# A change to a kernel

A Trainium2 kernel in raw Bass. Each change is traced through the code before it is run; then its result is given, and at the end why.

## The inputs

From the reference program:

~~~python
D_MODEL = 1024
BATCH = 1
SEQ = 512
DEPTH = 2
MIX_WIDTH = D_MODEL
PLE_DIM = 256
QBLOCK = 128
EPS = 1e-6
W_A = MIX_WIDTH // 4
POOL_WINDOWS = (2, 4, 8, 16)
N_POOL_GROUPS = 4
POOL_GC = W_A // N_POOL_GROUPS
W_B = MIX_WIDTH - W_A
DV_B = 128
H_B = W_B // DV_B
DK_B = DV_B // 2
B_ROT = DK_B // 4
ROPE_THETA = 500000.0
W_C = MIX_WIDTH // 2
DV_C = 128
H_C = W_C // DV_C
D_NOPE = 128
D_ROPE = 64
DQK_C = D_NOPE + D_ROPE
Q_LORA = 256
KV_LORA = 128
MLA_THETA = 10000.0
W_D = MIX_WIDTH - W_C
DK_D = 128
DV_D = 128
H_D = W_D // DV_D
CONV_K = 4
CHUNK = 64
CONV_CH = H_D * (2 * DK_D + DV_D)
EVEN_WIDTHS = (W_A, W_A, 2 * H_B * DK_B, 2 * H_B * DK_B, H_B * DV_B, W_B)
ODD_WIDTHS = (Q_LORA, KV_LORA, D_ROPE, W_C, CONV_CH, H_D, H_D, W_D)
N_MIXERS = 2
N_META = 16
BLOCK = 128
NEG_INF = -1e30
FOX_HEADS = 16
FOX_HEAD_DIM = D_MODEL // FOX_HEADS
FOX_IN = 3 * D_MODEL + FOX_HEADS
FOX_FORGET_BIAS = 2.0
HG_HEADS = 8
HG_KEY_DIM = 128
HG_VAL_DIM = D_MODEL // HG_HEADS
TOP_K = 2
def setup_inputs(seed=0):
    out = dict(first_inputs(seed))
    for name, value in second_inputs(seed + 1).items():
        if name != "x":
            out[name + "_2"] = value
    return out
def setup_inputs(seed=0):
    import zlib
    import numpy as np
    out = dict(_drawn_inputs(seed))
    spreads = {}
    factors = {'ev_pool_scale': 7.374,
     'ev_q_norm': 5.483,
     'ev_k_norm': 5.06,
     'ev_subln': 4.211,
     'od_q_a_norm': 8.0,
     'od_kv_a_norm': 8.0,
     'od_q_norm': 8.0,
     'od_k_norm': 8.0,
     'od_a_log': 2.766,
     'od_o_norm': 7.001,
     'meta_tokens_2': 3.446,
     'fox_norm_2': 6.846,
     'fox_b_f_2': 4.09,
     'fox_q_norm_2': 6.543,
     'fox_k_norm_2': 8.0,
     'hg_norm_2': 5.93,
     'hg_b_f_2': 29.049,
     'hg_lb_logits_2': 4.099,
     'hg_o_norm_2': 8.0,
     'moe_norm_2': 3.715,
     'moe_b_grp_2': 8.0,
     'moe_b_rt_2': 5.928}
    for name, (base, spread) in spreads.items():
        noise = np.random.default_rng([zlib.crc32(name.encode()), seed]).standard_normal(out[name].shape)
        drawn = base * np.exp(spread * noise) if base else spread * noise
        out[name] = jnp.asarray(drawn.astype(out[name].dtype))
    for name, factor in factors.items():
        out[name] = (out[name] * factor).astype(out[name].dtype)
    return out
~~~

## The kernel

This version passes the check below. Parts that the changes do not touch are left out, as marked.

~~~python
import math
import concourse.bass as bass
import numpy as np
from concourse import mybir
from collections import namedtuple
from contextlib import ExitStack
F32 = mybir.dt.float32
I32 = mybir.dt.int32
ALU = mybir.AluOpType
ACT = mybir.ActivationFunctionType
AX = mybir.AxisListType
P = 128
D = 1024
KD = D // P
SEQ, META = 512, 16
# ... lines 16 to 19 left out
XT = [1, 2, 3, 4]
# ... lines 21 to 25 left out
DQK = DNOPE + DROPE
HD = 4
FH, FD = 16, 64
HG = 8
NEXP, GROUPS, EPG, DFF = 32, 4, 8, 512
ROWS = 64
# ... lines 32 to 34 left out
def host_constants():
# ... lines 36 to 46 left out
    pairs = lambda b: (j[:, None] // (2 * b) == j[None, :] // (2 * b)) & (j[:, None] // b % 2 == 0) & (j[None, :] // b % 2 == 1)
# ... lines 48 to 57 left out
    c["steps"] = np.tile(ROWS * np.arange(1, 9, dtype=np.float64), (P, 1))
# ... lines 59 to 63 left out
    at, out = {}, []
    n = 0
    for k, v in c.items():
        at[k] = (n, v.shape[1])
# ... lines 68 to 73 left out
    def up(self, step=1):
        self.count += step
        return self.sem, step
    def at(self, n):
        return self.sem, self.base + n
    def last(self):
        return self.at(self.count)
class Program:
# ... lines 82 to 86 left out
        self.hT = sb("hidden_T", [P, KD, TOKENS])
# ... lines 88 to 94 left out
        self.arena = sb("arena", [P, self.arena_cols])
        self.psum = ctx.enter_context(nc.psum_tensor("psum", [P, 8, 512], F32))
        self.top = 0
        self.stop = 0
        self.chunks, self.slots, self.turns, self.earlier = [], [], [], []
# ... lines 100 to 106 left out
    def sig(self, *names):
        out = []
        for n in names:
            if n not in self.signals:
                self.signals[n] = Signal(self.sem(n))
            s = self.signals[n]
            s.base += s.count
            s.count = 0
            out.append(s)
        return out if len(out) > 1 else out[0]
# ... lines 117 to 119 left out
    def gain(self, n):
        return self.gains[:, n * KD:(n + 1) * KD]
    def take(self, *shape):
        n = int(np.prod(shape))
        ap = self.arena[:, self.top:self.top + n]
        self.top += n
        assert self.top <= self.arena_cols, (self.top, self.arena_cols)
        if len(shape) == 2:
            ap = ap.rearrange("p (a b) -> p a b", a=shape[0])
        if len(shape) == 3:
            ap = ap.rearrange("p (a b c) -> p a b c", a=shape[0], b=shape[1])
        return ap
# ... lines 132 to 134 left out
        earlier = [i for i in range(n) if self.slots[i] == slot]
# ... lines 136 to 143 left out
    def weights(self, n):
        _, k, w = self.chunks[n]
        return self.ring[:, self.slots[n], 0:k * w].rearrange("p (k w) -> p k w", k=k)
    def weights_wait(self, pe, n):
        pe.wait_ge(self.ring_in[self.slots[n]], 16 * self.turns[n])
    def chunk_used(self, n, signal):
        self.used[n] = (signal.sem, signal.base + signal.count)
    def feed(self, sp, upto):
        upto = min(upto, len(self.chunks))
        while self.fed < upto:
            n = self.fed
            src, k, w = self.chunks[n]
            if self.earlier[n] is not None:
                sp.wait_ge(*self.used[self.earlier[n]])
            at = 0
            for part in src if isinstance(src, list) else [src]:
                cols = part.shape[-1]
                sp.dma_start(self.weights(n)[:, :, at:at + cols], part.rearrange("(k p) w -> p k w", p=P)).then_inc(self.ring_in[self.slots[n]], 16)
                at += cols
            self.fed += 1
def row_of_all(ap1d, n):
    return ap1d.rearrange("(a n) -> a n", a=1).to_broadcast([P, n])
def stage_load_norm(g, gain, ring_upto):
# ... lines 167 to 181 left out
    sq, rows = g.take(2, D), g.take(4, D)
# ... lines 183 to 271 left out
    g.top = mark
# ... lines 273 to 275 left out
    rows = g.a["y_rows"][(NEXP - 2) * ROWS:].rearrange("(p n) (two c) -> p (n two) c", p=P, c=512)
    sp.dma_start(rows, zeros.to_broadcast([P, (OVER + 2) * ROWS // P * 2, 512])).then_inc(*g.y_rows_zeroed.up(16))
def zero_result_rows(g, sp):
    rows = g.a["y_rows"][0:(NEXP - 2) * ROWS].rearrange("(p n) c -> p (n c)", p=P).rearrange("p (m c) -> p m c", c=384)
# ... lines 280 to 282 left out
def inverse_root(g, pool, out, sums, scale, chain, done, times=None):
# ... lines 284 to 294 left out
        last = nc.tensor.matmul(out, l, r, start=i == 0, stop=i == len(left) - 1)
# ... lines 296 to 299 left out
    for _ in range(times):
# ... lines 301 to 319 left out
def stage_out(g, tiles, chunks, ring_upto, src=None, scratch=None, ahead=None):
# ... lines 321 to 326 left out
    grid = lambda ap, a: ap.rearrange("p (a b) -> p a b", a=a)
    flat_T, flat_S, flat_first, flat_few = scratch or (g.take(4 * 2048), g.take(8 * 512), g.take(1024), g.take(512 if leading else 0))
    T = [grid(flat_T[:, 2048 * n:2048 * n + 2048], 4) for n in range(4)]
    S = [[grid(flat_S[:, 512 * (4 * p + n):512 * (4 * p + n) + 512], 4) for n in range(4)] for p in range(2)]
    first = grid(flat_first, 2)
    if leading:
        few, part = grid(flat_few[:, 0:256], KD), grid(flat_few[:, 256:512], 2)
    pairs = [(1, 2), (3, 4)]
    rows = [row_blocks(src, pair) for pair in pairs]
    cols = weight_blocks(g, chunks)
    bank = lambda n: g.psum[:, n, :]
# ... lines 338 to 340 left out
    at = {job: i + 1 for i, job in enumerate(order)}
# ... lines 342 to 346 left out
    with nc.Block() as block:
        @block.tensor
        def _(pe):
# ... lines 350 to 377 left out
            g.weights_wait(pe, chunks[0])
# ... lines 379 to 382 left out
            g.weights_wait(pe, chunks[1])
# ... lines 384 to 402 left out
        def _(pool):
            if leading:
                nc.gpsimd.memset(few[:, :, META:], 0.0).then_inc(*padded.up())
                nc.gpsimd.tensor_copy(few[:, :, 0:META], g.hT[:, :, 0:META]).then_inc(*padded.up())
            for p in range(2):
                pool.wait_ge(*copied.at(p + 1))
                for i, half in ((0, 1), (1, 0), (1, 1)):
                    dst = out(p, i, half)
                    nc.gpsimd.tensor_tensor(dst, dst, first[:, p, :], ALU.add).then_inc(*shared.up())
        @block.scalar
        def _(act):
# ... lines 414 to 416 left out
            for p in range(2):
                act.wait_ge(*ready.at(at[1, p]))
                nc.scalar.activation(first[:, p, :], A(p), ACT.Copy).then_inc(*copied.up())
# ... lines 420 to 422 left out
        def _(dve):
# ... lines 424 to 451 left out
            def take(n, p):
                i, half = {2: (0, 0), 6: (0, 1), 5: (1, 1), 7: (1, 1), 3: (0, 1), 4: (1, 0)}[n]
                dve.wait_ge(*ready.at(at[n, p]))
                if n in (6, 4, 5):
                    dve.wait_ge(*shared.at(3 * p + {6: 1, 4: 2, 5: 3}[n]))
                if n == 3:
                    dve.wait_ge(*added.at(taken_at[6, p]))
                if n == 7:
                    dve.wait_ge(*added.at(taken_at[5, p]))
                dst = out(p, i, half)
                nc.vector.tensor_tensor(dst, dst, where[n](p), ALU.add).then_inc(*added.up())
            g.weights_wait(dve, chunks[0])
            g.weights_wait(dve, chunks[1])
# ... lines 465 to 468 left out
            if leading:
                for half in range(2):
                    dve.wait_ge(*gathered.at(3 + half))
                    dst = g.h[0:META, 0, 512 * half:512 * half + 512]
                    nc.vector.tensor_tensor(dst, dst, g.psum[0:META, 4 + 3 * half, :], ALU.add).then_inc(*led.up())
# ... lines 474 to 503 stand in the diff
    taken_at = {job: i + 1 for i, job in enumerate(takes)}
    sums = [(0, 0), (0, 1), (0, 2), (0, 3), (1, 0), (1, 1), (1, 2), (1, 3)]
    complete = {1: 4, 2: 5, 3: 7, 4: 8}
    with nc.Block() as block:
        @block.tensor
        def _(pe):
            def turn(kind, t):
                n = TILES[t][1]
                if kind == "norm":
                    pe.wait_ge(*scaled.at(nth[t] + 1))
                for half in range(2):
# ... lines 515 to 517 left out
                    for c in range(4 * half, 4 * half + 4):
                        src = rows[0:n, nth[t] % 2, c * P:(c + 1) * P] if kind == "norm" else g.h[0:n, t, c * P:(c + 1) * P]
                        last = nc.tensor.transpose(g.psum[:, 6 + half, (c % 4) * P:(c % 4) * P + n], src, g.c("identity")[0:n, 0:n])
                    last.then_inc(*transposed.up())
            def product(n, p):
                if n == 1:
                    pe.wait_ge(*moved.at(2 * turn_at["raw", pairs[p][0]] + 1))
                if n == 2:
                    pe.wait_ge(*moved.at(2 * turn_at["raw", pairs[p][0]] + 2))
# ... lines 527 to 550 left out
            def project(e):
                p, _, i, half = blocks[e]
                a = TILES[pairs[p][i]][0] - META
                if e >= 2:
                    pe.wait_ge(*multiplied.at(e - 1))
                w = g.weights(proj_chunk)
                products(nc, bank(4 + e % 2), [pT[:, k, a:a + P] for k in range(2)], [w[:, k, 512 * half:512 * half + 512] for k in range(2)]).then_inc(*proj_ready.up())
            for s in steps:
                if s == steps[-1]:
                    pe.wait_ge(*multiplied.at(len(blocks) - 1))
                    hold(g, bank(4 + len(blocks) % 2), 4)
                if s[0] == "turn":
                    turn(*s[1:])
                elif s[0] == "proj":
                    if s[1] == 0:
                        g.weights_wait(pe, proj_chunk)
                        pe.wait_ge(*p_in.at(16))
                    project(s[1])
                else:
                    if s == (1, 0):
                        g.weights_wait(pe, chunks[0])
                    product(*s)
                    if s == (4, 0):
# ... lines 574 to 583 stand in the diff
            def copy(p):
                act.wait_ge(*ready.at(at[1, p]))
                nc.scalar.activation(first[:, p, :], bank(p), ACT.Copy).then_inc(*copied.up())
            def sigmoid(e):
                p, n, i, half = blocks[e]
                if n == 2:
                    act.wait_ge(*ready.at(at[2, p]))
                    nc.scalar.activation(gates[:, e, :], bank(p), ACT.Sigmoid).then_inc(*gated.up())
                else:
                    act.wait_ge(*taken.at(taken_at[n, p]))
                    nc.scalar.activation(gates[:, e, :], gates[:, e, :], ACT.Sigmoid).then_inc(*gated.up())
            def square(t):
# ... lines 596 to 600 left out
                nc.scalar.activation(sq[0:n, :], g.h[0:n, t, :], ACT.Square, accum_out=ss[0:n, nth[t]:nth[t] + 1]).then_inc(*squared.up())
            def scale(t):
                n = TILES[t][1]
                act.wait_ge(*rooted.at(nth[t] + 1))
                if nth[t] >= 2:
                    act.wait_ge(*transposed.at(2 * turn_at["norm", (few + list(XT))[nth[t] - 2]] + 2))
                nc.scalar.activation(rows[0:n, nth[t] % 2, :], g.h[0:n, t, :], ACT.Copy, scale=rs[0:n, nth[t]:nth[t] + 1]).then_inc(*scaled.up())
            for t in few:
                square(t)
# ... lines 610 to 625 left out
            square(4)
            scale(4)
        @block.vector
        def _(dve):
            def move(kind, t):
                a, n = TILES[t]
                for half in range(2):
                    dve.wait_ge(*transposed.at(2 * turn_at[kind, t] + half + 1))
                    src = bank(6 + half).rearrange("p (c n) -> p c n", c=4)[:, :, 0:n]
                    dst = g.hT[:, 4 * half:4 * half + 4, a:a + n]
                    if kind == "norm":
                        nc.vector.tensor_tensor(dst, src, gain[:, 4 * half:4 * half + 4].unsqueeze(2).to_broadcast([P, 4, n]), ALU.mult).then_inc(*moved.up())
                    else:
                        nc.vector.tensor_copy(dst, src).then_inc(*moved.up())
            def row_sum(p, i):
                (a11, a12), (a21, a22) = row_blocks(g.hT, pairs[p])
                s = S[p]
                if i == 0:
                    dve.wait_ge(*moved.at(2 * turn_at["raw", pairs[p][1]] + 2))
# ... lines 645 to 648 left out
            def take(n, p):
                dve.wait_ge(*ready.at(at[n, p]))
                dve.wait_ge(*copied.at(p + 1))
                dst = value(p, {6: 3, 5: 7}.get(n, n))
                if n in (7, 3):
                    dve.wait_ge(*taken.at(taken_at[{7: 5, 3: 6}[n], p]))
# ... lines 655 to 662 stand in the diff
            row_sum(0, 1)
            move("raw", 3)
            move("raw", 4)
# ... lines 666 to 668 left out
            for t in few:
                move("norm", t)
            multiply(1)
            for p in range(2):
                for n in (6, 5, 7, 3, 4):
# ... lines 674 to 682 stand in the diff
        @block.gpsimd
        def _(pool):
            def root(t):
                n, i = TILES[t][1], nth[t]
                pool.wait_ge(*squared.at(i + 1))
                inverse_root(g, pool, rs[0:n, i:i + 1], ss[0:n, i:i + 1], 1.0 / D, chain, rooted)
            def add(e):
                p, _, i, half = blocks[e]
                pool.wait_ge(*multiplied.at(e + 1))
                dst = g.h[:, pairs[p][i], 512 * half:512 * half + 512]
                nc.gpsimd.tensor_tensor(dst, dst, gates[:, e, :], ALU.add).then_inc(*added.up())
# ... lines 694 to 698 left out
            g.weights_wait(pool, chunks[0])
            g.weights_wait(pool, chunks[1])
# ... lines 701 to 715 left out
    g.top = mark
def stage_even_in(g, chunks, ring_upto):
# ... lines 718 to 725 left out
    g.pooling = pooling = Pooling(g)
# ... lines 727 to 731 left out
    gain = g.take(2, 64)
    sq, qn = g.take(2, 384), g.take(2, 384)
# ... lines 734 to 737 left out
    S = [[g.take(4, P) for _ in range(4)] for _ in range(2)]
    rows = [row_blocks(g.hT, pair) for pair in PAIRS]
# ... lines 740 to 743 left out
    bank = lambda n: g.psum[:, n, 0:384]
# ... lines 745 to 762 left out
        r, half = C[n]
# ... lines 764 to 774 left out
    with nc.Block() as block:
# ... lines 776 to 873 left out
        def _(act):
            def square(i):
# ... lines 876 to 983 left out
            def take(m, n, p):
                dst = value(m, {6: 3, 5: 7}.get(n, n), p)
                dve.wait_ge(*ready.at(made_at[m, n, p]))
                dve.wait_ge(*copied.at(copied_at(m, p)))
                if n in (7, 3):
                    dve.wait_ge(*taken.at(taken_at(m, {7: 5, 3: 6}[n], p)))
                v.tensor_tensor(dst, dst, where[n](p), ALU.add).then_inc(*taken.up())
# ... lines 991 to 1071 left out
        def _(pool):
# ... lines 1073 to 1100 left out
            pooling.windows(pool)
    g.top = mark
def rotate(g, pool, x1, x2, cos, sin, tmp, groups, half, gchain, done):
# ... lines 1104 to 1106 left out
    if done.count:
        pool.wait_ge(*done.last())
# ... lines 1109 to 1115 left out
    op(x2, t[2], t[3], ALU.add).then_inc(*done.up())
class Pooling:
    def __init__(self, g):
        self.g = g
        self.loaded, self.zeroed, self.pooled, self.mixed, self.chain, self.done = g.sig(
            "pool_weights_loaded", "padding_zeroed", "pooled", "pool_product_ready", "gpsimd_step", "pool_gated")
# ... lines 1122 to 1127 stand in the diff
        sp.dma_start(self.scale, a["ev_pool_scale"].rearrange("a (n p) -> p (a n)", p=P), allow_slow_non_contiguous=True).then_inc(*self.loaded.up(16))
        first, width = self.g.const_at["pool"]
        sp.dma_start(self.factors, a["constants"][:, first:first + width].rearrange("p (n t) -> p n t", n=2)).then_inc(*self.loaded.up(16))
# ... lines 1131 to 1165 left out
            products(self.g.nc, self.g.psum[:, 5 + 2 * n, :], [self.wp[:, n, :]], [self.s[:, n, 0, 16:]]).then_inc(*self.mixed.up())
    def gate(self, dve):
        g = self.g
# ... lines 1169 to 1175 stand in the diff
    scored, peaked, expd, inverted, combined, turned, placed, mixed, taken, squared, rooted, rows_ready, rows_turned, rows_placed, chain, gchain, gated = g.sig(
# ... lines 1177 to 1182 stand in the diff
    free = pooling.factors.rearrange("p a n -> p (a n)")
    o, osq = [g.take(WB), free[:, 2 * DVB:2 * DVB + WB]], free[:, 0:2 * DVB].rearrange("p (a n) -> p a n", a=2)
    so = g.take(2, HB)
    jobs = [(t, h) for t in range(4) for h in range(HB)]
    N = len(jobs)
# ... lines 1188 to 1193 stand in the diff
            def scores(j):
                t, h = jobs[j]
                if j >= 2:
# ... lines 1197 to 1208 left out
            def values(j):
                t, h = jobs[j]
                pe.wait_ge(*placed.at(j + 1))
                if j >= 2:
                    pe.wait_ge(*taken.at(j - 1))
# ... lines 1214 to 1228 stand in the diff
                    turn(j - 3)
                if 4 <= j < N + 4:
                    if j == 4:
                        pe.wait_ge(*pooling.done.at(2))
                    values(j - 4)
                if j >= 14 and (j - 14) % HB in (0, 2):
# ... lines 1235 to 1242 stand in the diff
            for j in range(N + 6):
                if j < N:
                    t, h = jobs[j]
# ... lines 1246 to 1249 left out
                if 1 <= j < N + 1:
                    second = sc[:, (j - 1) % 4, 1, 0:cw(jobs[j - 1][0])]
                    act.wait_ge(*inverted.at(j))
                    nc.scalar.activation(second, second, ACT.Copy, scale=coef[:, (j - 1) % 4:(j - 1) % 4 + 1]).then_inc(*weighted.up())
# ... lines 1254 to 1268 left out
        def _(pool):
            for t in range(4):
                gate = hv(g.e_bg[:, t, :])
                nc.gpsimd.tensor_tensor(gate, gate, subln.unsqueeze(1).to_broadcast([P, HB, DVB]), ALU.mult).then_inc(*gated.up())
# ... lines 1273 to 1285 left out
        def _(dve):
# ... lines 1287 to 1300 left out
            def take(j):
                t, h = jobs[j]
                dve.wait_ge(*mixed.at(j + 1))
                if h == 0 and t >= 2:
                    dve.wait_ge(*rows_turned.at(2 * (t - 1)))
                v.tensor_scalar(o[t % 2][:, h * DVB:(h + 1) * DVB], mix_slot(j), inv[:, j % 6, 0:1], None, ALU.mult).then_inc(*taken.up())
# ... lines 1307 to 1310 left out
                dve.wait_ge(*chain.last())
                dve.wait_ge(*gated.at(t + 1))
                v.tensor_tensor(r, r, g.e_bg[:, t, :], ALU.mult).then_inc(*rows_ready.up())
# ... lines 1314 to 1323 stand in the diff
                    take(j - 5)
                if j >= 13 and (j - 13) % HB == 0 and j < N + 10:
                    finish_rows((j - 13) // HB)
                if j >= 15 and (j - 15) % HB in (0, 2):
                    place_rows((j - 15) // HB, (j - 15) % HB // 2)
    g.top = mark
def plan_odd(g):
    w = g.a["od_w_in"][0]
    chunks = [g.plan([w[:, 0:448], w[:, 2496:2504]], KD, 456)]
    chunks += [g.plan(w[:, 960 + 512 * n:1472 + 512 * n], KD, 512) for n in range(3)]
    chunks += [g.plan(w[:, 448:960], KD, 512), g.plan(w[:, 2504:3016], KD, 512)]
    up = [g.plan(g.a["od_w_uq"][0], 2, HC * DQK), g.plan(g.a["od_w_ukv"][0], 1, 1024)]
    out = [g.plan(g.a["od_w_out"][0][:, 512 * n:512 * n + 512], KD, 512) for n in range(2)]
    return chunks, up, out
def odd_layer(g, plans):
    chunks, up, out = plans
    g.top = 0
# ... lines 1341 to 1351 left out
    g.top = keep
    stage_delta(g, chunks[5], up[0], out[0] + 4)
    g.top = 0
    stage_out(g, XT, out, out[1] + 4)
def stage_odd_in(g, chunks, ring_upto):
# ... lines 1357 to 1366 left out
    sq = g.take(2, SEQ)
# ... lines 1368 to 1373 left out
    junk, low = g.take(4, 384), g.take(4, 384)
# ... lines 1375 to 1381 left out
    S = [[g.take(4, P) for _ in range(4)] for _ in range(2)]
# ... lines 1383 to 1392 left out
        r, half = C[n]
# ... lines 1394 to 1401 left out
    with nc.Block() as block:
        @block.tensor
        def _(pe):
# ... lines 1405 to 1411 left out
            def block_product(n, i):
                if n == 1:
                    if i % 2 == 0:
                        g.weights_wait(pe, chunks[1 + i // 2])
# ... lines 1416 to 1554 left out
        def _(pool):
# ... lines 1556 to 1570 left out
            pairs = low_ss.rearrange("p (t n) -> p n t", n=2)
# ... lines 1572 to 1594 left out
        def _(dve):
            v = nc.vector
            fl = lambda n: tmp[:, n, :].rearrange("p (t h) -> p t h", t=4)
            def gates(f):
# ... lines 1599 to 1624 left out
            def take(n, i):
                dst = spot({6: 3, 5: 7}.get(n, n), i)
                dve.wait_ge(*made.at(made_at[n, i]))
                dve.wait_ge(*copied.at(3 * i + 3))
                if n in (7, 3):
                    dve.wait_ge(*taken.at(taken_at({7: 5, 3: 6}[n], i)))
                v.tensor_tensor(dst, dst, where(n, i), ALU.add).then_inc(*taken.up())
# ... lines 1632 to 1684 left out
    g.top = mark
def stage_mla(g, up, gates, ring_upto):
# ... lines 1687 to 1696 left out
    scored, peaked, expd, map_turned, map_placed, mixed, rows_turned, rows_placed, inverted, taken, padded = g.sig(
        "scores_ready", "row_peaks", "probabilities", "maps_transposed", "first_map_placed",
        "mixed_ready", "rows_transposed", "rows_placed", "totals_inverted", "mixed_taken", "padding_zeroed")
    gain = [g.small[:, 320:512], g.take(DQK)]
# ... lines 1701 to 1703 left out
    sq = g.take(2, 2, DQK)
# ... lines 1705 to 1711 left out
    pT = g.o_low.rearrange("p t n -> p (t n)")[:, 0:1024].rearrange("p (a n) -> p a n", a=2)
# ... lines 1713 to 1716 left out
    pieces = {i: range(2 * i, 2 * i + 2) if i < 8 else range(3 * i - 8, 3 * i - 5) for i in range(12)}
    pieces[12], pieces[13] = range(28, 30), range(30, 32)
# ... lines 1719 to 1725 left out
    with nc.Block() as block:
# ... lines 1727 to 1853 left out
        def _(act):
            def square(i):
# ... lines 1856 to 1954 left out
            def take(j):
                t, h = jobs[j]
                dve.wait_ge(*mixed.at(j + 1))
                if h == 0 and t >= 2:
                    dve.wait_ge(*rows_turned.at(t - 1))
                w = total[:, j % 4:j % 4 + 1]
                v.reciprocal(w, w).then_inc(*inverted.up())
                dve.wait_ge(*inverted.last())
                v.scalar_tensor_tensor(o[:, t % 2, h * P:(h + 1) * P], value_bank(j), w, g.o_cgate[:, t, h * P:(h + 1) * P], ALU.mult, ALU.mult).then_inc(*taken.up())
# ... lines 1964 to 2014 left out
    g.top = mark
def stage_delta(g, gate_chunk, low_chunk, ring_upto):
# ... lines 2017 to 2027 left out
    mixed, started, outs, squared, rooted, normed, rows_turned, rows_placed = g.sig(
# ... lines 2029 to 2039 left out
    S, r, vn = (cut(shared, 512 * n, HD, P) for n in range(3))
# ... lines 2041 to 2052 left out
    blocks = lambda n, w: g.psum[:, n, 0:8 * w].rearrange("p (q w) -> p q w", q=8)
    eight = lambda x: slice(8 * x, 8 * x + 8)
    rows = lambda i: slice(32 * i, 32 * i + 32)
    bc = lambda ap: ap.unsqueeze(2).to_broadcast([P, HD, P])
    bank = lambda x, n: 2 * x + (n + 1) % 2
    other = lambda x, n: 2 * x + n % 2
    nth = lambda x, n: 2 * (n - 1) + x + 1
    half = lambda n, x: 2 * n + x + 1
# ... lines 2061 to 2064 left out
    with nc.Block() as block:
        @block.tensor
        def _(pe):
# ... lines 2068 to 2085 left out
            def first(x):
# ... lines 2087 to 2156 left out
            def update(n, x):
                if n == 0:
                    pe.wait_ge(*gate_out.at(3 + x))
                pe.wait_ge(*news.at(half(n, x)))
                for h in (2 * x, 2 * x + 1):
                    last = mm(H4(g.psum[:, 4 + x, :])[:, h % 2, :], kd[:, n, h, :], vn[:, h, :], start=True, stop=True)
                last.then_inc(*upds.up())
# ... lines 2164 to 2330 left out
        def _(pool):
# ... lines 2332 to 2363 left out
            for n in range(NCH):
                gate = H4(g.o_dgate[:, n, :])
# ... lines 2366 to 2372 left out
        def _(dve):
# ... lines 2374 to 2385 left out
            def first(x):
# ... lines 2387 to 2472 left out
    g.top = mark
# ... lines 2474 to 2476 left out
    chunks = [g.plan(w[:, 512 * n:512 * n + 512], KD, 512) for n in range(6)]
# ... lines 2478 to 2480 left out
    forget, chunks, out = plans
    g.top = 0
# ... lines 2483 to 2487 left out
def stage_fox_in(g, forget, chunks, ring_upto):
# ... lines 2489 to 2492 left out
    logits, gate, achain, cum_ready, cum_stored, padded, scaled_gain = g.sig(
# ... lines 2494 to 2499 left out
    gain = g.take(2, FD)
    sq, qn = g.take(2, 512), g.take(2, 512)
# ... lines 2502 to 2510 left out
    S = [spare[0:4], [ap[:, 0:512].rearrange("p (k n) -> p k n", k=4) for ap in (xs, ys, os)] + [spare[4]]]
    rows = [[[g.hT[:, 4 * k:4 * k + 4, P * t:P * t + P] for k in range(2)] for t in pair] for pair in PAIRS]
# ... lines 2513 to 2516 left out
    bank = lambda n: g.psum[:, n, :]
# ... lines 2518 to 2537 left out
        r, half = C[n]
# ... lines 2539 to 2546 left out
        r, half = (4, p) if n == "few" else C[n]
# ... lines 2548 to 2791 left out
            def take(m, n, p):
                dst = value(m, {6: 3, 5: 7}.get(n, n), p)
                dve.wait_ge(*ready.at(made_at[m, n, p]))
                dve.wait_ge(*copied.at(copied_at(m, p)))
                if n in (7, 3):
                    dve.wait_ge(*taken.at(taken_at(m, {7: 5, 3: 6}[n], p)))
                v.tensor_tensor(dst, dst, where[n](p), ALU.add).then_inc(*taken.up())
# ... lines 2799 to 2886 left out
    g.top = mark
# ... lines 2888 to 2905 left out
    sc, pT = g.take(4, 2, SEQ), g.take(2, 2, SEQ)
# ... lines 2907 to 3105 left out
    g.top = mark
# ... lines 3107 to 3110 left out
        self.layer = layer
        self.second = b
        self.up = [a, b, two_slots(0), two_slots(2)] if layer else [two_slots(0), a, b, two_slots(2)]
# ... lines 3114 to 3124 left out
        for half in range(2):
# ... lines 3126 to 3145 left out
        self.layer, self.a = layer, g.a
        self.w = g.take(KD, GROUPS + NEXP)
        self.bias = g.take(GROUPS + NEXP)
        self.gain = g.expert_gains[:, layer]
# ... lines 3150 to 3159 left out
        g.top = 0
        self.layer, self.tiles = layer, XT if layer else ALLT
# ... lines 3162 to 3168 left out
        self.weights = ExpertWeights(g, layer)
        self.router = Router(g, layer)
        self.top = g.top
# ... lines 3172 to 3177 left out
        self.scratch = block_sums, row_sums, first, rest[1]
# ... lines 3179 to 3183 left out
        g.top = self.top
        weights, tiles, places = self.weights, self.tiles, (self.gw, self.dest, self.slot, self.over)
# ... lines 3186 to 3188 left out
        g.top = 0
Route = namedtuple("Route", "sync tensor scalar gpsimd vector gates overflow overflow_slots rows_written fetched_rows used_rows rows_used")
def stage_route(g, tiles, keep, router, weights, gw, dest, slot, over, fetches):
# ... lines 3192 to 3201 left out
    gain = router.gain.rearrange("p k j -> p (k j)")
# ... lines 3203 to 3288 left out
        nc.tensor.matmul(C_by_expert, g.c("before"), by_expert, start=True, stop=False)
# ... lines 3290 to 3300 left out
        def take(side):
            act.wait_ge(*ready.at(T - 1 + side))
            cols, src = sides[side]
            nc.scalar.activation(turned_logits[part[1], cols, :], src[part[1], :, :], ACT.Copy).then_inc(*taken_a.up())
# ... lines 3305 to 3352 left out
        def take(side):
            dve.wait_ge(*ready.at(T - 1 + side))
            cols, src = sides[side]
            dve.wait_ge(*blank.at(2))
            v.tensor_copy(turned_logits[part[0], cols, :], src[part[0], :, :]).then_inc(*taken_v.up())
# ... lines 3358 to 3378 left out
        grid = lambda ap: ap.rearrange("p t (g e) -> p t g e", g=GROUPS)
# ... lines 3380 to 3412 left out
    def gates(dve):
# ... lines 3414 to 3425 left out
        v.tensor_tensor(bg, cnt.unsqueeze(2).to_broadcast([P, NEXP, 8]), g.c("steps").unsqueeze(1).to_broadcast([P, NEXP, 8]), ALU.is_gt).then_inc(*chain.up())
# ... lines 3427 to 3469 left out
def stage_experts(g, layer, tiles, keep, gw, dest, slot, over, weights, gains, route, finish, fetches):
# ... lines 3471 to 3485 left out
    gain = gains.rearrange("p k j -> p (k j)")
    up, down = weights.up, weights.down
# ... lines 3488 to 3509 left out
        return nc.vector.tensor_tensor(slot[:, :, 0:T], slot[:, :, 0:T], g.c("steps")[:, n:n + 1].unsqueeze(2).to_broadcast([P, 2, T]), ALU.subtract)
# ... lines 3511 to 3546 left out
        both = [m[:, :, ROWS * n:ROWS * n + ROWS].unsqueeze(2).to_broadcast([P, T, 2, ROWS]) for m in (match0, match1)]
# ... lines 3548 to 3558 left out
        _, t, k = jobs[n]
# ... lines 3560 to 3567 left out
    done, ma, oh, up_l, down_l, tu, rp, ur, si, ga, hT_, ps, pr, tv = g.over_sems
# ... lines 3569 to 3581 left out
    with nc.Block() as block:
# ... lines 3583 to 3616 left out
        def _(pe):
# ... lines 3618 to 3638 left out
            def fetching_pair(i):
                p, first, second = 3 * i + 1, 2, 3
# ... lines 3641 to 3664 left out
            def last_pair():
                p = PAIRS - 1
                first, second = NEXP - 2, NEXP - 1
# ... lines 3668 to 3939 left out
    for sig in (onehot, stepped, *turned, *placed):
        sig.count = PAIRS
    for b in range(3):
        for sig in up_in[b]:
            sig.count = 16 * len(range(b, NEXP, 3))
    for sig in dn_in:
        sig.count = 16 * PAIRS
# ... lines 3947 to 3949 left out
    for sig in (up_ready, hid, silu, h_turned, h_placed, dn_ready, y_placed):
        sig.count = NEXP
    g.top = mark
# ... lines 3953 to 3958 left out
def finish_norm(g, tiles, gain, ring_upto, weights):
# ... lines 3960 to 3964 left out
    rows = flat[:, 0:2 * D].rearrange("p (a n) -> p a n", a=2)
    sq = flat[:, 2 * D:3 * D]
    ss, rs = flat[:, 3 * D:3 * D + 5], flat[:, 3 * D + 8:3 * D + 13]
    def feed(sp, sems, up_ready, slots):
        if slots == 2:
            sp.wait_ge(sems[5], 16 * g.gathers)
            sp.wait_ge(up_ready.sem, up_ready.base + NEXP - 1)
        while g.fed < ring_upto and g.slots[g.fed] < slots:
            g.feed(sp, g.fed + 1)
# ... lines 3974 to 3986 left out
    def scalar(act):
        def square(i):
# ... lines 3989 to 4023 left out
def finish_store(g, tiles):
    added, stored = g.sig("residual_added", "output_stored")
    out = g.a["out"].rearrange("b (t p) d -> p (b t) d", p=P)
    def feed(sp, sems, up_ready, slots):
        pass
# ... lines 4029 to 4043 left out
def plan_hg(g):
    w = g.a["hg_w_in_2"][0]
    first = len(g.chunks) % 4
    column = {"q": 0, "f": D, "v": 2 * D, "g": 3 * D}
    chunks = {}
    for kind, half, slot in (("q", 0, 0), ("q", 1, 1), ("f", 0, 2), ("f", 1, 3), ("v", 0, 0), ("g", 0, 1), ("v", 1, 0), ("g", 1, 1)):
        a = column[kind] + 512 * half
        chunks[kind, half] = g.plan(w[:, a:a + 512], KD, 512, (first + slot) % 4)
# ... lines 4052 to 4055 left out
    chunks, out = plans
    g.top = 0
# ... lines 4058 to 4061 left out
def stage_hg(g, chunks, out):
    nc = g.nc
    ready, freed, vfreed, loaded, bound, exps, sig, kept, logs, chain, cumd = g.sig(
        "product_ready", "bank_read_by_scalar", "bank_read_by_vector", "layer_vectors_loaded", "exp_inputs", "gate_exps", "forget_sigmoids", "keys_ready",
        "log_gates", "vector_step", "gates_cumulated")
    padded, parted, turned, few_in = g.sig("padding_zeroed", "parts_placed", "heads_transposed", "few_values_loaded")
    subbed, exped, used, producted, maskd, summed, blocks, assembled = g.sig(
# ... lines 4069 to 4080 left out
    A, kT, on, S, kTm, osq = cut(s3, 0, 2, SEQ), cut(s3, 1024, 2, SEQ), cut(s3, 2048, 2, SEQ), cut(s3, 3072, 2, P), cut(s3, 3328, 2, P), cut(s3, 3584, 4, P)
# ... lines 4082 to 4086 left out
    gain = g.small[:, 498:499]
    first_decay = g.small[:, 512:640].rearrange("p (h t) -> p h t", h=HG)
    masks = g.c("masks").rearrange("p (e t) -> p e t", e=6)
    bank = lambda n: g.psum[:, n, :]
# ... lines 4091 to 4095 left out
    first = g_v[:, 4, 0:768].rearrange("p (a n) -> p a n", a=3)
# ... lines 4097 to 4126 left out
    pieces = {}
    for it, more in dense.items():
        pieces[it] = [(len(units) + i, k) for i in range(len(more)) for k in range(KD)]
# ... lines 4130 to 4155 left out
    with nc.Block() as block:
# ... lines 4157 to 4369 left out
        def _(act):
# ... lines 4371 to 4418 left out
            def square(h):
# ... lines 4420 to 4499 left out
        def _(dve):
# ... lines 4501 to 4527 left out
            def mask(h):
# ... lines 4529 to 4531 left out
                grid = lambda ap: ap.rearrange("p (e c t) -> p e c t", e=6, c=4)
# ... lines 4533 to 4552 left out
            def gate(h):
# ... lines 4554 to 4577 left out
            def take(n, i):
                r, half = {6: (0, 1), 5: (1, 1), 7: (1, 1), 3: (0, 1), 4: (1, 0)}[n]
                dst = spot(i, r, half)
                dve.wait_ge(*made.at(made_at[n, i]))
                dve.wait_ge(*copied.at(i + 1))
                if n in (7, 3):
                    dve.wait_ge(*taken.at(taken_at({7: 5, 3: 6}[n], i)))
                v.tensor_tensor(dst, dst if n in (7, 3) else first[:, i % 3, :], where(n, i), ALU.add).then_inc(*taken.up())
# ... lines 4586 to 4632 left out
            for it in range(ITS):
                for s in range(8):
                    if (it, s) == (0, 5):
                        dve.wait_ge(*cumd.at(8))
                        v.tensor_tensor(first_decay, g_b[:, :, META - 1:META].to_broadcast([P, HG, META]), g_b[:, :, 0:META], ALU.subtract).then_inc(*kept.up())
# ... lines 4638 to 4646 left out
                    if s == 1 and it >= 3:
                        gate(it - 3)
# ... lines 4649 to 4654 left out
                    for u in ends.get(8 * it + s - 1, []):
                        if by_vector(u):
                            evict(u)
def plan_first_half(g):
    a = g.a
    even = [g.plan(a["ev_w_in"][0][:, 0:512], KD, 512)] + [g.plan(a["ev_w_in"][0][:, 512 + 384 * n:896 + 384 * n], KD, 384) for n in range(8)]
    even_out = [g.plan(a["ev_w_out"][0][:, 512 * n:512 * n + 512], KD, 512) for n in range(2)]
    return even, even_out
def plan_ple(g, layer):
    proj = g.plan(g.a["ple_w_proj"][layer], 2, D)
    return [g.plan(g.a["ple_w_gate"][layer][:, 512 * n:512 * n + 512], KD, 512) for n in range(2)], proj
def build(nc, a, const_at):
    with ExitStack() as ctx:
        g = Program(nc, ctx, a, const_at)
        plans = {}
        plans["even"] = plan_first_half(g)
        plans["ple0"] = plan_ple(g, 0)
        plans["odd"] = plan_odd(g)
        plans["ple1"] = plan_ple(g, 1)
        plans["fox"] = plan_fox(g)
        plans["hg"] = plan_hg(g)
# ... lines 4676 to 4686 stand in the diff
        experts = fox_layer(g, plans["fox"])
        experts.run(g, plans["hg"][0]["f", 1] + 1)
        experts = hg_layer(g, plans["hg"])
# ... lines 4690 to 4696 left out
def kernel(**inputs):
# ... lines 4698 to 4702 left out
    at, constants = host_constants()
    laid = {name: _np.ascontiguousarray(inputs[name]) for name in _INS}
    laid["p_T"] = _np.ascontiguousarray(_np.transpose(_np.asarray(inputs["p"])[:, 0], (0, 2, 1)))
    laid["od_conv_T"] = _np.ascontiguousarray(_np.transpose(_np.asarray(inputs["od_conv_w"])[0], (1, 0)))
    laid["ev_pool_w"] = _np.ascontiguousarray(_np.asarray(inputs["ev_pool_w"])[0])
    norms = _np.concatenate([_np.asarray(inputs[n]).reshape(-1, D) for n in ("norm_g", "fox_norm_2", "hg_norm_2", "moe_norm_2")])
# ... lines 4709 to 4713 left out
    args["out"] = nc.dram_tensor("out_0", (1, SEQ, D), F32, kind="ExternalOutput").ap()
# ... lines 4715 to 4720 left out
~~~

## The check

Each version is built for the chip and then run in the instruction-level simulator with its race detector on. The run must end, and the outputs must be finite and agree with the reference within bounds. A version can fail by a data race, a semaphore race, a deadlock, NaN or inf, wrong values, a read of memory that it has not written, or a refusal by the build. The simulator fills memory that was never written with NaN and refuses most reads of bytes that still belong to an earlier tile. The race detector takes semaphore waits and drains, with what follows from them, as order. Queue order serves between TensorE's matmuls and transposes, except in the row-tile case below; on another engine it does not order a compute instruction's write after an earlier compute instruction's read, whatever the distance. It also counts as data races, when nothing orders them, two engines on one PSUM bank and 32-partition quadrant, reads included; two matmuls from different row tiles of one tiling mode into one bank and quadrant; and two Pool instructions in which different Q7 cores both read or both write the same 16 partitions, the cores being counted from each operand's start partition. A wait on an engine's compute instruction covers its earlier compute instructions. Most reads of SBUF or PSUM bytes last written under another tensor's name are refused, padding included.

## Change 1, to the kernel above

~~~diff
--- before.py
+++ after.py
@@ -474,30 +474,40 @@
             for n, p in takes[2:]:
                 take(n, p)
     g.top = mark
-def stage_ple(g, layer, chunks, proj_chunk, tiles, gain, ring_upto):
+PAIRS_OF_TILES = [(1, 2), (3, 4)]
+PLE_BLOCKS = [(0, 2, 0, 0), (1, 2, 0, 0), (0, 7, 1, 1), (0, 3, 0, 1), (0, 4, 1, 0), (1, 7, 1, 1), (1, 3, 0, 1), (1, 4, 1, 0)]
+Parked = namedtuple("Parked", "proj square out_scratch low high")
+def stage_ple(g, layer, chunks, proj_chunk, tiles, gain, ring_upto, parked=None):
     nc = g.nc
     mark = g.top
     p_in, ready, gated, multiplied, added, proj_ready = g.sig("inputs_loaded", "product_ready", "gate_ready", "gate_applied", "residual_added", "gate_product_ready")
     squared, rooted, scaled, transposed, moved, chain = g.sig("rows_squared", "norm_ready", "rows_scaled", "rows_transposed", "transposed_moved", "gpsimd_step")
     copied, taken, summed, weighted = g.sig("values_copied", "bank_read_by_vector", "block_sums_ready", "weight_sums_ready")
-    pT = g.take(2, SEQ)
+    pT = None if parked else g.take(2, SEQ)
+    if parked:
+        g.top = parked.low
     T = [g.take(4, 512) for _ in range(4)]
     S = [[g.take(4, P) for _ in range(4)] for _ in range(2)]
+    if parked:
+        g.top = parked.high
     first, gates = g.take(2, 512), g.take(8, 512)
-    sq, rows = g.take(D), g.take(2, D)
+    sq, rows = parked.square if parked else g.take(D), g.take(2, D)
     ss, rs = g.take(5), g.take(5)
     few = [0] if 0 in tiles else []
-    pairs = [(1, 2), (3, 4)]
+    pairs = PAIRS_OF_TILES
     operands = [block_products(row_blocks(g.hT, pair), weight_blocks(g, chunks), S[p], T) for p, pair in enumerate(pairs)]
     bank = lambda n: g.psum[:, n, :]
     where = lambda n, p: bank(p) if n < 3 else bank(2) if n in (4, 6, 7) else bank(3)
     steps = [("turn", "raw", 1), ("turn", "raw", 2), (1, 0), ("turn", "raw", 3), (2, 0), ("turn", "raw", 4), ("proj", 0), (1, 1), (2, 1)]
     steps += [("turn", "norm", t) for t in few] + [("proj", 1), (6, 0), (5, 0), (7, 0), ("proj", 2), (3, 0), ("proj", 3), (4, 0), ("proj", 4)]
     steps += [(6, 1), (5, 1), ("turn", "norm", 1), (7, 1), ("proj", 5), ("turn", "norm", 2), (3, 1), ("proj", 6), (4, 1), ("proj", 7), ("turn", "norm", 3), ("turn", "norm", 4)]
+    if parked:
+        steps = [("turn", "raw", 1), ("turn", "raw", 2), (1, 0), ("turn", "raw", 3), (2, 0), ("turn", "raw", 4), (1, 1), (6, 0), (2, 1), (5, 0), (7, 0), (3, 0), (4, 0)]
+        steps += [(6, 1), (5, 1), (7, 1), ("turn", "norm", 1), (3, 1), (4, 1), ("turn", "norm", 2), ("turn", "norm", 3), ("turn", "norm", 4)]
     at = {job: i + 1 for i, job in enumerate(s for s in steps if s[0] in range(1, 8))}
     turn_at = {s[1:]: i for i, s in enumerate(s for s in steps if s[0] == "turn")}
     nth = {t: i for i, t in enumerate(few + list(XT))}
-    blocks = [(0, 2, 0, 0), (1, 2, 0, 0), (0, 7, 1, 1), (0, 3, 0, 1), (0, 4, 1, 0), (1, 7, 1, 1), (1, 3, 0, 1), (1, 4, 1, 0)]
+    blocks = PLE_BLOCKS
     block_at = {block[:2]: e for e, block in enumerate(blocks)}
     value = lambda p, n: gates[:, block_at[p, n], :]
     takes = [(n, p) for p in range(2) for n in (6, 5, 7, 3, 4)]
@@ -574,10 +584,12 @@
                         g.chunk_used(chunks[0], ready)
                     if s == (3, 1):
                         g.chunk_used(chunks[1], ready)
-            g.chunk_used(proj_chunk, proj_ready)
+            if not parked:
+                g.chunk_used(proj_chunk, proj_ready)
         @block.sync
         def _(sp):
-            sp.dma_start(pT, g.a["p_T"][layer].rearrange("(k p) t -> p k t", p=P)).then_inc(*p_in.up(16))
+            if not parked:
+                sp.dma_start(pT, g.a["p_T"][layer].rearrange("(k p) t -> p k t", p=P)).then_inc(*p_in.up(16))
             g.feed(sp, ring_upto)
         @block.scalar
         def _(act):
@@ -655,8 +667,9 @@
                 nc.vector.tensor_tensor(dst, dst if n in (7, 3) else first[:, p, :], where(n, p), ALU.add).then_inc(*taken.up())
             def multiply(e):
                 dve.wait_ge(*gated.at(e + 1))
-                dve.wait_ge(*proj_ready.at(e + 1))
-                nc.vector.tensor_tensor(gates[:, e, :], gates[:, e, :], bank(4 + e % 2), ALU.mult).then_inc(*multiplied.up())
+                if not parked:
+                    dve.wait_ge(*proj_ready.at(e + 1))
+                nc.vector.tensor_tensor(gates[:, e, :], gates[:, e, :], parked.proj[e] if parked else bank(4 + e % 2), ALU.mult).then_inc(*multiplied.up())
             move("raw", 1)
             move("raw", 2)
             row_sum(0, 0)
@@ -674,9 +687,9 @@
                     take(n, p)
                     if n in (7, 3, 4):
                         multiply(block_at[p, n])
-                    if p and n == 5:
+                    if p and n == (7 if parked else 5):
                         move("norm", 1)
-                    if p and n == 7:
+                    if p and n == (4 if parked else 7):
                         move("norm", 2)
             move("norm", 3)
             move("norm", 4)
@@ -1122,6 +1135,7 @@
         self.wp = g.take(2, P)
         self.scale = g.take(2)
         self.s = g.take(2, 2, 16 + SEQ)
+        self.end = g.top
         self.factors = g.take(2, SEQ)
     def load(self, sp):
         a = self.g.a
@@ -1169,7 +1183,14 @@
         for n in range(2):
             dve.wait_ge(*self.mixed.at(n + 1))
             g.nc.vector.scalar_tensor_tensor(g.hT[:, n, META:], g.psum[:, 5 + 2 * n, :], self.scale[:, n:n + 1], g.e_gate[:, n, :], ALU.mult, ALU.mult).then_inc(*self.done.up())
-def stage_even_attention(g, ring_upto):
+def park_products(g):
+    low, high = 2 * (16 + SEQ) + 2 * SEQ, g.pooling.end
+    first, second = g.arena[:, 0:4 * 512], g.pooling.s.rearrange("p a b n -> p (a b n)")
+    grid = lambda ap, e: ap[:, 512 * e:512 * e + 512]
+    proj = [grid(first, e) for e in range(4)] + [grid(second, e) for e in range(4)]
+    scratch = (g.arena[:, low:low + 8192], g.arena[:, low + 8192:low + 12288], g.arena[:, high:high + 1024], None)
+    return Parked(proj, g.arena[:, 0:D], scratch, low, high)
+def stage_even_attention(g, ring_upto, proj_chunk, parked):
     nc = g.nc
     mark = g.top
     pooling, lam, subln = g.pooling, g.e_lam, g.e_subln
@@ -1177,6 +1198,7 @@
         "scores_ready", "row_peaks", "exponentials", "totals_inverted", "maps_combined", "heads_transposed", "heads_placed", "mixed_ready", "mixed_taken",
         "heads_squared", "norm_ready", "rows_scaled", "rows_transposed", "rows_placed", "vector_step", "gpsimd_step", "gates_scaled")
     weighted = g.sig("values_copied")
+    p_in, proj_ready, proj_taken = g.sig("inputs_loaded", "product_ready", "bank_read_by_vector")
     strip = g.small[:, 512:1024]
     peak, total, inv, coef = g.take(4, 2), g.take(4, 2), g.take(6, 2), g.take(4)
     sc, aT = g.take(4, 2, SEQ), g.take(2, SEQ)
@@ -1188,6 +1210,10 @@
     cw = lambda t: P * (t + 1)
     hv = lambda a: a.rearrange("p (h d) -> p h d", h=HB)
     mix_slot = lambda j: g.psum[:, 5 + j % 2, 0:P]
+    input_block = lambda t, k: g.hT[:, 2 + (2 * t + k) % 6, META + P * (3 - (2 * t + k) // 6):META + P * (4 - (2 * t + k) // 6)]
+    proj_order = [5, 7, 0, 1, 2, 3, 4, 6]
+    pieces = {4: [(0, 0)], 5: [(0, 1)], 24: [(6, 0)], 25: [(6, 1)], 30: [(7, 0)], 31: [(7, 1)]}
+    pieces.update({j: [(q, 0), (q, 1)] for q, j in ((1, 7), (2, 9), (3, 11), (4, 13), (5, 18))})
     with nc.Block() as block:
         @block.tensor
         def _(pe):
@@ -1214,15 +1240,32 @@
                 products(nc, mix_slot(j), [aT[:, j % 2, k * P:(k + 1) * P] for k in range(t + 1)], [g.e_v[:, k, h * DVB:(h + 1) * DVB] for k in range(t + 1)]).then_inc(*mixed.up())
             def turn_rows(t, half):
                 pe.wait_ge(*rows_ready.at(t + 1))
+                if half == 0:
+                    pe.wait_ge(*proj_taken.at(5 + t))
                 if 2 * t + half > 0:
                     pe.wait_ge(*rows_placed.at(2 * t + half))
                 for c in range(3):
                     last = nc.tensor.transpose(g.psum[:, 7, c * P:(c + 1) * P], o[t % 2][:, (3 * half + c) * P:(3 * half + c + 1) * P], g.c("identity"))
                 last.then_inc(*rows_turned.up())
+            def project(q, k):
+                p, _, i, half = PLE_BLOCKS[proj_order[q]]
+                if (q, k) == (0, 0):
+                    g.weights_wait(pe, proj_chunk)
+                    pe.wait_ge(*p_in.at(64))
+                    pe.wait_ge(*pooling.done.at(2))
+                if q and k == 0:
+                    pe.wait_ge(*proj_taken.at(q))
+                if q > 4 and k == 0:
+                    pe.wait_ge(*rows_placed.at(2 * (q - 4)))
+                last = nc.tensor.matmul(g.psum[:, 7, :], input_block(PAIRS_OF_TILES[p][i] - 1, k), g.weights(proj_chunk)[:, k, 512 * half:512 * half + 512], start=k == 0, stop=k == 1)
+                if k:
+                    last.then_inc(*proj_ready.up())
             pooling.products(pe)
             for j in range(N + 11):
                 if j < N:
                     scores(j)
+                for q, k in pieces.get(j, []):
+                    project(q, k)
                 if j == 3:
                     hold(g, g.psum[:, 7, :], 2)
                 if 3 <= j < N + 3:
@@ -1235,8 +1278,13 @@
                     if j == N + 8:
                         hold(g, g.psum[:, 0, :], 4)
                     turn_rows((j - 14) // HB, (j - 14) % HB // 2)
+            g.chunk_used(proj_chunk, proj_ready)
         @block.sync
         def _(sp):
+            g.feed(sp, proj_chunk + 1)
+            for t in range(4):
+                at = 2 + 2 * t % 6
+                sp.dma_start(g.hT[:, at:at + 2, META + P * (3 - 2 * t // 6):META + P * (4 - 2 * t // 6)], g.a["p_T"][0][:, P * t:P * t + P].rearrange("(k p) t -> p k t", p=P)).then_inc(*p_in.up(16))
             g.feed(sp, ring_upto)
         @block.scalar
         def _(act):
@@ -1314,10 +1362,16 @@
             def place_rows(t, half):
                 dve.wait_ge(*rows_turned.at(2 * t + half + 1))
                 v.tensor_copy(g.hT[:, 2 + 3 * half:5 + 3 * half, META + t * P:META + (t + 1) * P], g.psum[:, 7, 0:384].rearrange("p (c n) -> p c n", c=3)).then_inc(*rows_placed.up())
+            def park(q):
+                dve.wait_ge(*proj_ready.at(q + 1))
+                v.tensor_copy(parked.proj[proj_order[q]], g.psum[:, 7, :]).then_inc(*proj_taken.up())
             pooling.gate(dve)
             for j in range(N + 12):
                 if j < N:
                     peaks(j)
+                for q, k in pieces.get(j - 1, []):
+                    if k:
+                        park(q)
                 if 1 <= j < N + 1:
                     invert(j - 1)
                 if 5 <= j < N + 5:
@@ -4676,11 +4730,11 @@
         even, even_out = plans["even"]
         stage_load_norm(g, g.gain(0), even[3])
         stage_even_in(g, even, even_out[0] + 2)
-        stage_even_attention(g, even_out[0] + 4)
-        g.top = 0
-        stage_out(g, XT, even_out, even_out[1] + 4)
+        parked = park_products(g)
         gate, proj = plans["ple0"]
-        stage_ple(g, 0, gate, proj, XT, g.gain(1), plans["odd"][0][0] + 4)
+        stage_even_attention(g, even_out[0] + 4, proj, parked)
+        stage_out(g, XT, even_out, even_out[1] + 4, None, parked.out_scratch)
+        stage_ple(g, 0, gate, proj, XT, g.gain(1), plans["odd"][0][0] + 4, parked)
         odd_layer(g, plans["odd"])
         gate, proj = plans["ple1"]
         stage_ple(g, 1, gate, proj, ALLT, g.gain(2), plans["fox"][0] + 4)
~~~

### Trace

1. Hunks in order.
- `stage_ple` head: `parked` option; `pT` dropped; `T`, `S` at `parked.low`; `first`, `gates`, `rows` at `parked.high`; `sq` at `parked.square`; `steps` without "proj".
- PE and SP of `stage_ple`: `chunk_used(proj_chunk)` and the `pT` load skipped.
- `multiply`: reads `parked.proj[e]`, loses the `proj_ready` wait; norm moves shift.
- `Pooling.end`.
- `park_products`: `proj` at arena 0:2048 and in `pooling.s`; `square` at arena 0:1024; scratch for `stage_out`.
- Attention: signals `p_in`, `proj_ready`, `proj_taken`; `input_block`, `pieces`.
- PE: `project` into bank 7; new wait in `turn_rows`; `chunk_used`.
- SP: `feed(proj_chunk + 1)`, four DMAs into `hT`.
- DVE: `park(q)`.
- `build`: new arguments, `g.top = 0` removed.

2. Sizes. W_B = 768, so HB = 6 and N = 24. PE runs j = 0..34 and DVE j = 0..35. The last `pieces` key is 31, and `park(7)` comes at DVE j = 32, inside the range.

3. Ring feed. Chunks are even 0..8, even_out 9 and 10, proj 11, gate 12 and 13. The old feed went to 13; the new first feed goes to 12 and then to 13, so the same chunks are fed by the end of attention. Does any chunk below 13 need `used[11]`? With four slots, as `len(g.chunks) % 4` suggests, chunk 15 follows chunk 11; it is fed in `stage_ple` up to 14 + 4, after `used[11]` is set in attention. `proj` has one part, so `16 * turns` holds.

4. Staged inputs. `2 + 2*t % 6` gives 2, 4, 6, 2 and the token block `3 - 2t//6` gives 3, 3, 3, 2. `input_block(t, k)` gives channels 2..7 at block 3 for 2t+k = 0..5, and channels 2, 3 at block 2 for t = 3. These match the DMAs. Four DMAs give 64 and PE waits `p_in.at(64)`, the full count, so no partial value is awaited.

5. Are staged blocks overwritten too early? q maps to e = 5, 7, 0, 1, 2, 3, 4, 6, with tiles t = 3, 3, 0, 2, 1, 0, 1, 2. Block 2 (t = 3) is read at q = 0, 1. `place_rows(2, ·)` follows `turn_rows(2)`, which waits `proj_taken.at(7)`. `place_rows(3, ·)` follows `proj_taken.at(8)`, which follows the last matmul through `proj_ready`. The reads are therefore complete before the copies. Whether scores read `hT` channels 2..7 lies in omitted lines.

6. Bank 7, start. `pooling.products` writes bank 7 for n = 1 and `gate` reads it; `project(0, 0)` waits `pooling.done.at(2)`. The `hold` at j = 3 writes bank 7 before `project` at j = 4, in PE order, and is unchanged. Between (0,0) at j = 4 and (0,1) at j = 5 the printed PE work uses `mix_slot(0)`, bank 5; the banks of `scores` and `turn` are omitted.

7. Bank 7, middle. `turn_rows` runs at j = 14, 16, 20, 22, 26, 28, 32, 34.
- t = 0 at j = 14 waits `proj_taken.at(5)`, park(4) at DVE j = 14.
- q = 5 at j = 18 waits `rows_placed.at(2)`, placed at DVE j = 17.
- t = 1 at j = 20 waits `proj_taken.at(6)`, park(5) at DVE j = 19.
- q = 6 at j = 24 waits `rows_placed.at(4)` (DVE j = 23); its group closes at 25, and t = 2 at j = 26 waits count 7, parked at DVE j = 26.
- q = 7 at j = 30 waits count 6 (DVE j = 29); t = 3 at j = 32 waits count 8.
Each writer of bank 7 waits on the previous reader, and no transpose falls inside an open group.

8. Deadlock? At PE j = 26, `scores` is past N and `turn(23)`, `values(22)` precede `turn_rows`. DVE must reach park(6) at j = 26, needing `take(20)` from `values(20)` at PE j = 24: done. At PE j = 7, `proj_taken.at(1)` needs DVE j = 6: `peaks(6)` precedes the park and `scores(6)` is issued. At PE j = 14, DVE needs `peaks(14)`, and `scores(14)` precedes `turn_rows`. At PE j = 9, 11, 13 the parks sit at DVE j = 8, 10, 12. No cycle appears. `project(0,0)` waits on `gate`, the first DVE work.

9. Park destinations. e = 5, 7, 4, 6 go to `pooling.s`, 2·2·528 = 2112 columns, of which 2048 are used. `pooling.products` reads `s` on PE before `proj_ready`, and Pool's windows ran in the earlier stage. e = 0..3 go to arena 0:2048, parked from DVE j = 10. `low` = 2·528 + 2·512 = 2080 suggests that region holds the pooling inputs and `e_gate`, last read by `gate` on DVE. Is that read ordered before the DVE write? `park` waits `proj_ready`, behind PE's wait on `pooling.done.at(2)`: ordered. The actual layout of `e_*` is omitted. All views are of one tensor, `arena`, so no name changes.

10. Scratch. `stage_out` uses 2080:14368 and `high:high+1024`. Overlap with `pooling.s` needs `s` to start below 14368; its offset is set in omitted lines. Before it sit q, k, v and gate buffers of 4·768 = 3072 columns each, 12288 in all, which is exactly the scratch length, consistent with `low + 12288`. `stage_ple` takes 4·2048 + 8·512 = 12288 from `low`, the same span, then 1024 + 4096 + 2048 + 10 from `high`. The total against `arena_cols` cannot be formed.

11. `sq` aliases `proj[0]` and `proj[1]` (arena 0:1024). Does `square(t)` write before `multiply(0)` and `multiply(1)` read? With XT, `few` is empty. `square(1)` needs tile 1 complete: `complete[1] = 4` adds, and each `add(e)` waits `multiplied.at(e + 1)`. The wait lines of `square` are omitted, but four adds in the order of `sums` or `blocks` include a multiply count of at least 4 for e = 3, covering multiplies 0 and 1 on DVE. The alias is ordered if `square` waits on `added`, which tile correctness already needs.

12. Removed waits in `stage_ple`. `project` waited `multiplied` only for banks 4, 5. The last step still waits `multiplied.at(7)` and holds bank 4, now without readers. Is the new order free of cycles? PE: (7,1), norm 1, (3,1), (4,1), norm 2. DVE: take(7,1), multiply, move norm 1, take 3, multiply, take 4, multiply, move norm 2. Norm 1 needs `scale(1)` on ACT, whose order is omitted; tile 1 needs e = 3, from take(3,0), earlier. If ACT issues `sigmoid(5)` before `scale(1)`, it needs take(7,1), which precedes the turn on PE. If `scale(2)` precedes `sigmoid(6)`, tile 2 needs only e ≤ 4. If `sigmoid(6)` preceded `scale(1)` a cycle would form, yet the old order also turned norm 1 before (3,1), so it cannot. (6,0) now precedes (2,1); it writes bank 2, and (2,1) adds onto bank 1 after `copy(1)`; those waits are omitted. DVE reaches take(6,0) only after `multiply(1)`, which needs (2,1), issued after (6,0) without dependence on that take in printed lines.

13. Signals. "bank_read_by_vector" and "product_ready" are new names in attention's list and do not duplicate it; `sig` rebases them, and `used[11]` stores an absolute count.

14. Weighing. No printed line yields a fault. The riskiest new access is the reuse of bank 7, closed by `pe.wait_ge(*proj_taken.at(5 + t))` and `rows_placed.at(2 * (q - 4))`. Residual risk lies in omitted waits around the reordered products and the `sq` alias. The forecast is a pass.

Verdict before the run: it passes the check (chance of passing: 66 in 100).

### Result

The version passed the check. It also gave the right result on a Trainium2 chip.

## Why change 1 passed

A near version failed with a data race:

~~~text
PsumBankConflict: PSUM bank conflict (core 0): DVE READ(psum) and the earlier PE WRITE(psum) both use PSUM bank 5, partitions 0-31, and nothing orders them: the earlier instruction is PE instruction #375 and engine DVE is only synchronized with PE instructions through #373.
Prior Instruction I-1510 :  PE Matmult wait:S[heads_placed]>=18 out=[dt.float32@psum_set+2816:[[4096, 128], [1, 128]]] in=[dt.float32@arena_set+8352:[[24464, 128], [1, 128]], dt.float32@arena_set+22534:[[24464, 128], [1, 128]]] start_tensor_calc=True stop_tensor_calc=True tile_size=(128, 128) tile_position=(0, 0)  update:S[mixed_ready]++1
[cut]
~~~

From that version to this one (the hunks that bear on the fault; 3 others are left out):

~~~diff
--- before.py
+++ after.py
@@ -1210,7 +1210,9 @@
     cw = lambda t: P * (t + 1)
     hv = lambda a: a.rearrange("p (h d) -> p h d", h=HB)
-    mix_slot = lambda j: g.psum[:, 5, 2 * P * (j % 2):2 * P * (j % 2) + P]
+    mix_slot = lambda j: g.psum[:, 5 + j % 2, 0:P]
     input_block = lambda t, k: g.hT[:, 2 + (2 * t + k) % 6, META + P * (3 - (2 * t + k) // 6):META + P * (4 - (2 * t + k) // 6)]
-    pieces = {3 + 3 * e + k: (e, k) for e in range(8) for k in range(2)}
+    proj_order = [5, 7, 0, 1, 2, 3, 4, 6]
+    pieces = {4: [(0, 0)], 5: [(0, 1)], 24: [(6, 0)], 25: [(6, 1)], 30: [(7, 0)], 31: [(7, 1)]}
+    pieces.update({j: [(q, 0), (q, 1)] for q, j in ((1, 7), (2, 9), (3, 11), (4, 13), (5, 18))})
     with nc.Block() as block:
         @block.tensor
@@ -1239,4 +1241,6 @@
             def turn_rows(t, half):
                 pe.wait_ge(*rows_ready.at(t + 1))
+                if half == 0:
+                    pe.wait_ge(*proj_taken.at(5 + t))
                 if 2 * t + half > 0:
                     pe.wait_ge(*rows_placed.at(2 * t + half))
@@ -1244,12 +1248,15 @@
                     last = nc.tensor.transpose(g.psum[:, 7, c * P:(c + 1) * P], o[t % 2][:, (3 * half + c) * P:(3 * half + c + 1) * P], g.c("identity"))
                 last.then_inc(*rows_turned.up())
-            def project(e, k):
-                p, _, i, half = PLE_BLOCKS[e]
-                if (e, k) == (0, 0):
+            def project(q, k):
+                p, _, i, half = PLE_BLOCKS[proj_order[q]]
+                if (q, k) == (0, 0):
                     g.weights_wait(pe, proj_chunk)
                     pe.wait_ge(*p_in.at(64))
-                if e and k == 0:
-                    pe.wait_ge(*proj_taken.at(e))
-                last = nc.tensor.matmul(g.psum[:, 6, :], input_block(PAIRS_OF_TILES[p][i] - 1, k), g.weights(proj_chunk)[:, k, 512 * half:512 * half + 512], start=k == 0, stop=k == 1)
+                    pe.wait_ge(*pooling.done.at(2))
+                if q and k == 0:
+                    pe.wait_ge(*proj_taken.at(q))
+                if q > 4 and k == 0:
+                    pe.wait_ge(*rows_placed.at(2 * (q - 4)))
+                last = nc.tensor.matmul(g.psum[:, 7, :], input_block(PAIRS_OF_TILES[p][i] - 1, k), g.weights(proj_chunk)[:, k, 512 * half:512 * half + 512], start=k == 0, stop=k == 1)
                 if k:
                     last.then_inc(*proj_ready.up())
~~~

The projection needs a full PSUM bank during attention, and the choice of bank decides the case. By the Trainium skill, PSUM — Partial Sum Buffer, two engines on one bank and quadrant collide even on disjoint columns; the message applies the same rule.

The near version took bank 6 for `project` and packed both mix slots into bank 5: `g.psum[:, 5, 2 * P * (j % 2):2 * P * (j % 2) + P]`. The output of I-1510, `psum_set+2816`, is 5·512 + 256, the odd slot, and it updates `mixed_ready`, so it belongs to `values(j)`. `values(1)` waits on no `take`; from j = 2 on, `values(j)` waits `taken.at(j - 1)`, which covers `take(j - 2)` but not `take(j - 1)`. The DVE reader is likely `take(j - 1)` on columns 0:128 of bank 5.

Those waits also stand in this version. `mix_slot = lambda j: g.psum[:, 5 + j % 2, 0:P]` protects them: `take(j - 1)` reads the other bank, and the same-bank reader is `take(j - 2)`, which is awaited.

The projection therefore shares bank 7, with a wait at each handover: `pooling.done.at(2)` before the first product, `proj_taken.at(q)` between products, `proj_taken.at(5 + t)` before `turn_rows`, and `rows_placed.at(2 * (q - 4))` before q = 5, 6, 7. Dropping any of these was not run.

The trace in hindsight. Step 7 holds, though no run isolates it: every bank 7 handover recounts as written, with parks at DVE j = 14, 19, 26, 32 before `turn_rows` and `rows_placed` counts 2, 4, 6 before q = 5, 6, 7. Step 6 named `mix_slot` without testing why its two banks matter, which is where the near version broke.

Steps 3 (four ring slots), 9 and 10 (arena layout) rested on guesses. Steps 5, 6, 11 and 12 rested on left-out lines: the reads of `scores`, the banks of `scores` and `turn`, the waits of `square`, the ACT order. The pass settles the space total, the `sq` alias and the reordered products for the checker; the chip run gave the right result.

To carry over. When new PE work needs a PSUM bank in a pipelined stage, check that double-buffered slots still sit in different banks, since a wait two steps back orders only the same slot. Where the new work shares a bank instead, match each write to a wait on that bank's previous reader.
